# A change to a kernel

A Trainium2 kernel in raw Bass for eight cores. Each change is traced through the code before it is run; then its result is given, and at the end why.

## The reference

~~~python
import jax, jax.numpy as jnp
from jax import lax
import numpy as np
D_MODEL = 2048
BATCH = 8
SEQ = 2048
DEPTH = 4
CHUNK = 64
QBLK = 128
EPS = 1e-6
A_HEADS = 8
A_NOPE = 128
A_ROPE = 64
A_VDIM = 128
A_QLORA = 512
A_KVLORA = 256
ROPE_THETA = 10000.0
B_HEADS = 8
B_HDIM = 128
B_PREV = 8
B_BAND = (B_PREV + 1) * CHUNK
REL_CLIP = 128
SG_WIDTH = D_MODEL
SG_GROUPS = 8
SG_LEN = 128
A_WIDTH = A_HEADS * A_VDIM
B_WIDTH = B_HEADS * B_HDIM
AB_WIDTH = A_WIDTH + B_WIDTH
AB_IN = A_QLORA + A_KVLORA + A_ROPE + 3 * B_WIDTH + AB_WIDTH
N_EVEN = (DEPTH + 1) // 2
N_ODD = DEPTH // 2
kernel_name = "hybrid_mla_bandattn_gmlp_sandwich_adaln"
def rmsnorm(x, g):
    xf = x.astype(jnp.float32)
    y = xf * lax.rsqrt(jnp.mean(xf * xf, axis=-1, keepdims=True) + EPS)
    return y.astype(x.dtype) * g
def layernorm(x, g, b):
    xf = x.astype(jnp.float32)
    mu = jnp.mean(xf, axis=-1, keepdims=True)
    var = jnp.mean(jnp.square(xf - mu), axis=-1, keepdims=True)
    return ((xf - mu) * lax.rsqrt(var + EPS)).astype(x.dtype) * g + b
def rope(x, pos):
    half = x.shape[-1] // 2
    freqs = ROPE_THETA ** (-jnp.arange(half, dtype=jnp.float32) / half)
    ang = pos[:, None] * freqs[None, :]
    cos = jnp.cos(ang)[:, None, :].astype(x.dtype)
    sin = jnp.sin(ang)[:, None, :].astype(x.dtype)
    x1, x2 = x[..., :half], x[..., half:]
    return jnp.concatenate([x1 * cos - x2 * sin, x1 * sin + x2 * cos], axis=-1)
def chunk_causal_attention(q, k, v):
    bsz, s_len, h, dk = q.shape
    nb = s_len // QBLK
    scale = dk ** -0.5
    qb = q.reshape(bsz, nb, QBLK, h, dk).swapaxes(0, 1)
    kchunk = jnp.arange(s_len) // CHUNK
    def one(args):
        qi, i = args
        s = jnp.einsum('bqhd,bkhd->bhqk', qi, k, preferred_element_type=jnp.float32) * scale
        qchunk = (i * QBLK + jnp.arange(QBLK)) // CHUNK
        mask = kchunk[None, :] <= qchunk[:, None]
        p = jax.nn.softmax(jnp.where(mask, s, -jnp.inf), axis=-1)
        return jnp.einsum('bhqk,bkhd->bqhd', p.astype(v.dtype), v)
    o = lax.map(one, (qb, jnp.arange(nb)))
    return o.swapaxes(0, 1).reshape(bsz, s_len, h, v.shape[-1])
def chunk_band_attention(q, k, v, rel_table):
    bsz, s_len, h, d = q.shape
    nc = s_len // CHUNK
    scale = d ** -0.5
    pad = ((0, 0), (B_PREV * CHUNK, 0), (0, 0), (0, 0))
    kp = jnp.pad(k, pad)
    vp = jnp.pad(v, pad)
    rel = (B_PREV * CHUNK + jnp.arange(CHUNK))[:, None] - jnp.arange(B_BAND)[None, :]
    bias = rel_table[:, jnp.clip(rel, -REL_CLIP, REL_CLIP) + REL_CLIP].astype(jnp.float32)
    def one(i):
        qi = lax.dynamic_slice_in_dim(q, i * CHUNK, CHUNK, axis=1)
        kb = lax.dynamic_slice_in_dim(kp, i * CHUNK, B_BAND, axis=1)
        vb = lax.dynamic_slice_in_dim(vp, i * CHUNK, B_BAND, axis=1)
        s = jnp.einsum('bqhd,bkhd->bhqk', qi, kb, preferred_element_type=jnp.float32) * scale + bias[None]
        valid = (i - B_PREV) * CHUNK + jnp.arange(B_BAND) >= 0
        p = jax.nn.softmax(jnp.where(valid[None, None, None, :], s, -jnp.inf), axis=-1)
        return jnp.einsum('bhqk,bkhd->bqhd', p.astype(vb.dtype), vb)
    o = lax.map(one, jnp.arange(nc))
    return o.swapaxes(0, 1).reshape(bsz, s_len, h, d)
def mla_band_mixer(h, w_in, g_q, w_uq, g_kv, w_ukv, rel_table, w_out, pos):
    bsz, s_len, _ = h.shape
    z = h @ w_in
    o1 = A_QLORA
    o2 = o1 + A_KVLORA
    o3 = o2 + A_ROPE
    o4 = o3 + B_WIDTH
    o5 = o4 + B_WIDTH
    o6 = o5 + B_WIDTH
    cq, ckv, kr, bq, bk, bv, gate = jnp.split(z, [o1, o2, o3, o4, o5, o6], axis=-1)
    q = (rmsnorm(cq, g_q) @ w_uq).reshape(bsz, s_len, A_HEADS, A_NOPE + A_ROPE)
    q = jnp.concatenate([q[..., :A_NOPE], rope(q[..., A_NOPE:], pos)], axis=-1)
    kv = (rmsnorm(ckv, g_kv) @ w_ukv).reshape(bsz, s_len, A_HEADS, A_NOPE + A_VDIM)
    kr = rope(kr[:, :, None, :], pos)
    k = jnp.concatenate([kv[..., :A_NOPE], jnp.broadcast_to(kr, (bsz, s_len, A_HEADS, A_ROPE))], axis=-1)
    oa = chunk_causal_attention(q, k, kv[..., A_NOPE:]).reshape(bsz, s_len, A_WIDTH)
    shp = (bsz, s_len, B_HEADS, B_HDIM)
    ob = chunk_band_attention(bq.reshape(shp), bk.reshape(shp), bv.reshape(shp), rel_table)
    ob = ob.reshape(bsz, s_len, B_WIDTH)
    y = jnp.concatenate([oa, ob], axis=-1) * jax.nn.silu(gate)
    return y @ w_out
def spatial_gating_mixer(h, w_in, ln_g, ln_b, w_s, b_s, w_out):
    bsz, s_len, _ = h.shape
    u, v, gate = jnp.split(h @ w_in, 3, axis=-1)
    v = layernorm(v, ln_g, ln_b)
    n = s_len // SG_LEN
    dg = SG_WIDTH // SG_GROUPS
    v = v.reshape(bsz, n, SG_LEN, SG_GROUPS, dg)
    cpos = jnp.arange(SG_LEN) // CHUNK
    mask = cpos[None, :] <= cpos[:, None]
    ws = jnp.where(mask[None], w_s, jnp.zeros((), w_s.dtype))
    sv = jnp.einsum('gij,bnjgd->bnigd', ws, v) + b_s.T[:, :, None]
    y = u * sv.reshape(bsz, s_len, SG_WIDTH) * jax.nn.silu(gate)
    return y @ w_out
def setup_inputs(seed: int = 0) -> dict:
    key = jax.random.key(seed)
    ks = jax.random.split(key, 20)
    f32 = jnp.float32
    nrm = lambda k, shp, s: jax.random.normal(k, shp, f32) * s
    return {
        "x": nrm(ks[0], (BATCH, SEQ, D_MODEL), 1.0),
        "c": nrm(ks[1], (BATCH, D_MODEL), 1.0),
        "w_mod": nrm(ks[2], (DEPTH, D_MODEL, 3 * D_MODEL), 0.5 * D_MODEL ** -0.5),
        "b_mod": nrm(ks[3], (DEPTH, 3 * D_MODEL), 0.01),
        "g_pre": 1.0 + nrm(ks[4], (DEPTH, D_MODEL), 0.05),
        "g_post": 1.0 + nrm(ks[5], (DEPTH, D_MODEL), 0.05),
        "ab_w_in": nrm(ks[6], (N_EVEN, D_MODEL, AB_IN), D_MODEL ** -0.5),
        "a_g_q": 1.0 + nrm(ks[7], (N_EVEN, A_QLORA), 0.05),
        "a_w_uq": nrm(ks[8], (N_EVEN, A_QLORA, A_HEADS * (A_NOPE + A_ROPE)), A_QLORA ** -0.5),
        "a_g_kv": 1.0 + nrm(ks[9], (N_EVEN, A_KVLORA), 0.05),
        "a_w_ukv": nrm(ks[10], (N_EVEN, A_KVLORA, A_HEADS * (A_NOPE + A_VDIM)), A_KVLORA ** -0.5),
        "b_rel_bias": nrm(ks[11], (N_EVEN, B_HEADS, 2 * REL_CLIP + 1), 0.5),
        "ab_w_out": nrm(ks[12], (N_EVEN, AB_WIDTH, D_MODEL), AB_WIDTH ** -0.5),
        "sg_w_in": nrm(ks[13], (N_ODD, D_MODEL, 3 * SG_WIDTH), D_MODEL ** -0.5),
        "sg_ln_g": 1.0 + nrm(ks[14], (N_ODD, SG_WIDTH), 0.05),
        "sg_ln_b": nrm(ks[15], (N_ODD, SG_WIDTH), 0.01),
        "sg_w_s": nrm(ks[16], (N_ODD, SG_GROUPS, SG_LEN, SG_LEN), 0.5 * SG_LEN ** -0.5),
        "sg_b_s": 1.0 + nrm(ks[17], (N_ODD, SG_GROUPS, SG_LEN), 0.05),
        "sg_w_out": nrm(ks[18], (N_ODD, SG_WIDTH, D_MODEL), SG_WIDTH ** -0.5),
    }
def reference(x, c, w_mod, b_mod, g_pre, g_post, ab_w_in, a_g_q, a_w_uq, a_g_kv, a_w_ukv,
              b_rel_bias, ab_w_out, sg_w_in, sg_ln_g, sg_ln_b, sg_w_s, sg_b_s, sg_w_out):
    pos = jnp.arange(x.shape[1], dtype=jnp.float32)
    cs = jax.nn.silu(c)
    for l in range(DEPTH):
        mod = cs @ w_mod[l] + b_mod[l]
        shift, scale, gate = jnp.split(mod[:, None, :], 3, axis=-1)
        h = rmsnorm(x, g_pre[l]) * (1 + scale) + shift
        i = l // 2
        if l % 2 == 0:
            y = mla_band_mixer(h, ab_w_in[i], a_g_q[i], a_w_uq[i], a_g_kv[i], a_w_ukv[i],
                               b_rel_bias[i], ab_w_out[i], pos)
        else:
            y = spatial_gating_mixer(h, sg_w_in[i], sg_ln_g[i], sg_ln_b[i], sg_w_s[i],
                                     sg_b_s[i], sg_w_out[i])
        x = x + gate * rmsnorm(y, g_post[l])
    return x
~~~

## The kernel

This version passes the check below. Parts that the changes do not touch are left out, as marked.

~~~python
import numpy as np
from contextlib import ExitStack
import concourse.bass as bass
import concourse.mybir as mybir
from concourse.bass_utils import run_bass_kernel_spmd
F32 = mybir.dt.float32
BF16 = mybir.dt.bfloat16
AF = mybir.ActivationFunctionType
ALU = mybir.AluOpType
S = 2048
D = 2048
DEPTH = 4
# ... lines 13 to 34 left out
class Prog:
    NS = 16
    def __init__(self, nc, es):
        self.nc = nc
        self.sem = {e: es.enter_context(nc.semaphore("s_" + e)) for e in CE}
# ... lines 40 to 48 left out
        self.pend = {e: ([], [], []) for e in CE}
# ... lines 50 to 74 left out
    def op(self, eng, fn, r=(), w=(), wp=(), sig=True, dma=False):
# ... lines 76 to 79 left out
        wp = [u for t in wp for u in (t, *t.al)]
        mine = ()
        if eng != "pe":
            xs = [t for t in (*r, *w, *wp) if t.psum]
# ... lines 84 to 96 left out
        else:
            xs = ()
# ... lines 99 to 174 left out
def build(depth=DEPTH):
# ... lines 176 to 178 left out
        return nc.dram_tensor(name, list(shape), dt, kind="ExternalInput").ap()
    def dscr(name, shape, dt):
        return nc.dram_tensor(name, list(shape), dt).ap()
    x_in = din("x", [S, D])
# ... lines 183 to 206 left out
    XS = [dscr("XA", [S, D], F32), dscr("XB", [S, D], F32)]
# ... lines 208 to 210 left out
    with es:
        def sb(name, shape, dt):
            return es.enter_context(nc.sbuf_tensor(name, list(shape), dt))
        RG = [sb("RG0", [128, 32800], BF16), sb("RG1", [128, 32800], BF16)]
        G = [RG[r][:, 0:32768].rearrange("p (k t) -> p k t", t=2048) for r in range(2)]
        W = sb("W", [128, 16384], BF16)
        R = sb("R", [128, 11 * 2048 + 32], BF16)
# ... lines 218 to 220 left out
        st = sb("st", [128, 64], F32)
# ... lines 222 to 233 left out
        V_t = [cut_toks(516 * i, 516 * (i + 1)) for i in range(8)]
        GX_t = [Tok("GX%d" % i) for i in range(2)]
        PS_t = [Tok("PS%d" % i, psum=True) for i in range(8)]
# ... lines 237 to 241 left out
        X_t = {id(XS[0]): [Tok("XA%d" % i) for i in range(16)], id(XS[1]): [Tok("XB%d" % i) for i in range(16)],
# ... lines 243 to 245 left out
        def gt(r, ks, ts_):
            return [GT[r][k][t] for k in ks for t in ts_]
        T16 = range(16)
        def Rb(a, n):
            x = 32 if a >= 24 else 0
            assert a >= 24 or a + n <= 24
            return R[:, a * 512 + x:(a + n) * 512 + x]
        def Rf(a, n):
            return Rb(a, n).bitcast(F32)
        def RT(a, n):
            ks = []
            for k in range(a, a + n):
                if 16 <= k < 24:
                    ks += cut_toks(512 * (k - 16), 512 * (k - 15))
                else:
                    ks.append(Rt[k])
            return list(dict.fromkeys(ks))
# ... lines 263 to 268 left out
        def bank(b):
            return PS[:, b * 512:(b + 1) * 512]
# ... lines 271 to 275 left out
        def act(o, i, func, r, w=(), wp=(), bias=None, scale=None, accum=None):
            kw = {}
            if bias is not None:
                kw["bias"] = bias
            if scale is not None:
                kw["scale"] = scale
            if accum is not None:
                kw["accum_out"] = accum
            P.op("act", lambda e: e.activation(out=o, in_=i, func=func, **kw), r=r, w=w, wp=wp)
        def ts(eng, o, i, s1, s2, op0, op1, r, w=(), wp=()):
# ... lines 286 to 289 left out
        def stt(eng, o, i0, sc, i1, op0, op1, r, w=(), wp=()):
            P.op(eng, lambda e: e.scalar_tensor_tensor(o, i0, sc, i1, op0, op1), r=r, w=w, wp=wp)
        def tt(eng, o, i0, i1, op, r, w=(), wp=()):
            P.op(eng, lambda e: e.tensor_tensor(o, i0, i1, op), r=r, w=w, wp=wp)
        def cp(eng, o, i, r, w=(), wp=()):
            P.op(eng, lambda e: e.tensor_copy(o, i), r=r, w=w, wp=wp)
        def recip(o, i, r, w=(), wp=()):
            P.op("dve", lambda e: e.reciprocal(o, i), r=r, w=w, wp=wp)
        def mset(eng, o, val, w=(), wp=()):
            P.op(eng, lambda e: e.memset(o, val), w=w, wp=wp)
        def dma(q, o, i, r=(), w=(), wp=()):
            P.op(q, lambda e: e.dma_start(out=o, in_=i), r=r, w=w, wp=wp, dma=True)
# ... lines 302 to 308 left out
        def newst():
            si = rr["st"] % 8
            rr["st"] += 1
            return si * 8, [st_t[si]]
        def tile(t):
            return slice(t * 128, (t + 1) * 128)
        def rstd_of(c, s_, n, k=0):
            act(st[:, c + k + 1:c + k + 2], st[:, c + k:c + k + 1], AF.Sqrt, r=s_, w=s_, bias=EPS, scale=1.0 / n)
            recip(st[:, c + k + 2:c + k + 3], st[:, c + k + 1:c + k + 2], r=s_, w=s_)
            return st[:, c + k + 2:c + k + 3]
        def wload(view, src, toks):
            dma("pool", view, src.rearrange("(k p) c -> p k c", p=128), w=toks)
        def strip_rows(v):
            return v.rearrange("(j c) -> j c", c=512).unsqueeze(1).to_broadcast([4, 32, 512])
        class Mods:
            def __init__(self, thirds, nkc, bufs, hl, hlt, rt, rtt, lag):
                self.lag, self.clock, self.at = lag, 0, []
                self.hl, self.hlt = hl, hlt
                self.loads = [(th, j, kc) for th in thirds for j in range(4) for kc in range(0, 16, nkc)]
                self.nkc, self.bufs, self.rt, self.rtt = nkc, bufs, rt, rtt
                self.nl = 0
                self.nop = 0
                self.pend = None
                self.row = None
                self.total = len(self.loads) * nkc
            def left(self):
                return self.total - self.nop + (1 if self.pend or self.row else 0)
            def load(self):
                if self.nl < len(self.loads) and self.nl < self.nop // self.nkc + len(self.bufs):
                    (l, k), j, kc = self.loads[self.nl]
                    buf, toks = self.bufs[self.nl % len(self.bufs)]
                    c0 = k * 2048 + j * 512
                    wload(buf.rearrange("p (k c) -> p k c", c=512), w_mod[l, kc * 128:(kc + self.nkc) * 128, c0:c0 + 512], toks)
# ... lines 342 to 348 stand in the diff
                n = self.nop // self.nkc
                (l, k), j, kc = self.loads[n]
                q = self.nop % self.nkc
                kc += q
                buf, toks = self.bufs[n % len(self.bufs)]
                if j == 0 and kc == 8:
                    dma("sp", self.rt, strip_rows(b_mod[l, k * 2048:(k + 1) * 2048]), w=self.rtt)
                w = buf[:, q * 512:(q + 1) * 512]
                sc = ccol_t[:, kc:kc + 1]
                if kc == 0:
                    ts("dve", acc[:], w, sc, None, ALU.mult, None, r=toks + [c_t], w=[acc_t])
                else:
                    stt("dve", acc[:], w, sc, acc[:], ALU.mult, ALU.add, r=toks + [c_t, acc_t], w=[acc_t])
                self.nop += 1
                if kc == 15:
                    self.pend = ((l, k), j)
                    self.ready = False
                return True
            def prep(self):
                if self.pend is None or self.ready:
                    return False
                self.ready = True
                hi, lo = self.hl[:, 0:512], self.hl[:, 512:1024]
                cp("dve", hi, acc[:], r=[acc_t], w=self.hlt)
                tt("dve", lo, acc[:], hi, ALU.subtract, r=[acc_t] + self.hlt, wp=self.hlt)
                return True
# ... lines 375 to 387 left out
            def finish(self):
                if self.row is None or self.clock < self.row[2]:
                    return False
                l, k, _ = self.row
                self.row = None
                rt, rtt = self.rt, self.rtt
                if k == 1:
                    stt("dve", rt, rt, 1.0, acc[:], ALU.add, ALU.mult, r=[acc_t] + rtt, w=rtt)
                elif k == 2:
                    tt("dve", rt, rt, acc[:], ALU.mult, r=[acc_t] + rtt, w=rtt)
                dma("sp", MODROW[l, k].rearrange("(j c) -> j c", c=512), rt[0:128:32, :], r=rtt, w=[MR_t[l][k]])
                return True
        def rep_row(v):
            return v.unsqueeze(0).to_broadcast([128, v.shape[0]])
        def consts():
            dma("sp", ccol_t[:], ccol[:, :], wp=[c_t])
            dma("sp", crep_t[:], crep[:, :], wp=[c_t])
# ... lines 405 to 408 left out
        def b3(v):
            return v.rearrange("p (a b) -> p a b", b=256)
        def xbuf(t, hx):
            k = (t + 2) % 3
            if k == 2:
                return b3(Wf(16, 8)), WT(16, 8)
            if hx is None:
                return b3(Rf(24 + 8 * k, 8)), RT(24 + 8 * k, 8)
            return G[hx][:, 8 * k:8 * k + 8, 1024:1536].bitcast(F32), gt(hx, range(8 * k, 8 * k + 8), range(8, 12))
        def htbuf(t):
            k, a = HT_[t % 2]
            return (Rb(a, 4), RT(a, 4)) if k == "R" else (Wb(a, 4), WT(a, 4))
        def load_ab(l):
            dma("sp", Rf(A_KB, 8), rep_row(MODROW[l, 1]), r=[MR_t[l][1]], w=RT(A_KB, 8))
            dma("sp", Rf(B_KB, 8), rep_row(MODROW[l, 0]), r=[MR_t[l][0]], w=RT(B_KB, 8))
        def h_scale(x, xt, ht, htt):
            c, s_ = newst()
            act(b3(ht), x, AF.Square, r=xt, w=s_ + htt, accum=st[:, c:c + 1])
            rs = rstd_of(c, s_, D)
            stt("dve", x, x, rs, b3(Rf(A_KB, 8)), ALU.mult, ALU.mult, r=xt + s_ + RT(A_KB, 8), w=xt)
# ... lines 429 to 439 stand in the diff
                pt = PS_t[bs:bs + 4]
                x, xt = xbuf(t, hx)
                c, s_ = newst()
                act(G[yr][:, :, tile(t)], ps.rearrange("p (k c) -> p k c", c=128), AF.Square, r=pt, w=s_ + gt(yr, T16, [t]), accum=st[:, c:c + 1])
                rs = rstd_of(c, s_, D)
                stt("dve", ps, ps, rs, Rf(0, 8), ALU.mult, ALU.mult, r=s_ + RT(0, 8), w=pt)
                tt("dve", x, x, b3(ps), ALU.add, r=pt + xt, w=xt)
                dma("sp", b3(Xnext[tile(t), :]), x, r=xt, w=[X_t[id(Xnext)][t]])
            def chain_b(t):
                x, xt = xbuf(t, hx)
# ... lines 450 to 467 stand in the diff
                else:
                    if t >= 1:
                        chain_b(t - 1)
                        if t + 2 < 16:
                            loadx(t + 2)
            if not last:
                chain_b(15)
        def out_mm(yr, wout, t, cg, n, ym):
            b = 4 * (t % 2) + cg
            wv, wt = wout(cg, n)
            mm(bank(b), G[yr][:, ym[n], tile(t)], wv, n == 0, n == 15, r=[GT[yr][ym[n]][t]] + wt, w=[PS_t[b]], sig=(n == 15))
        YC = [0, 1, 2, 3, 4, 5, 6, 8, 9, 7, 10, 11, 12, 13, 14, 15]
        def load_lowrank_rows(i):
            dma("sp", Wf(28, 2), rep_row(a_g_q[i]), w=WT(28, 2))
            dma("sp", Wf(30, 1), rep_row(a_g_kv[i]), w=WT(30, 1))
        def load_lowrank_rest(i):
            wload(Wb(0, 10).rearrange("p (k c) -> p k c", c=320), ab_w_in[i, :, 512:832], WT(0, 10))
            for kc in range(4):
                dma("pool", Wb(12 + kc, 1).rearrange("p (h c) -> p h c", c=64),
                    a_w_uq[i, kc * 128:(kc + 1) * 128, :].rearrange("p (h c) -> p h c", c=192)[:, :, 128:192], w=WT(12 + kc, 1))
        def cq_tile(t, hr, yr, wcq, wcqt, late=None, split=None):
            b = nb() if split is None else split
# ... lines 490 to 492 left out
            sgt = gt(yr, [ch], range(4 * q, 4 * q + 4))
# ... lines 494 to 499 left out
            def rest():
                c, s_ = newst()
                act(sg, bank(b), AF.Square, r=[PS_t[b]], w=s_ + sgt, accum=st[:, c:c + 1])
                rs = rstd_of(c, s_, 512)
# ... lines 504 to 514 left out
        def ckv_pass(hr, yr):
            Y = G[yr]
# ... lines 517 to 526 left out
            def ckv(t):
# ... lines 528 to 532 left out
                c, s_ = newst()
# ... lines 534 to 536 left out
                act(tmp, bank(b)[:, 0:256], AF.Square, r=[PS_t[b]], w=s_ + tmt, accum=st[:, c:c + 1])
                rs = rstd_of(c, s_, 256)
                tt("dve", tmp[:, 0:64], kr, RC[:, cs], ALU.mult, r=[PS_t[b]] + RT(0, 4), w=tmt)
                tt("dve", tmp[:, 64:128].rearrange("p (a c) -> p a c", c=32), swap(kr.rearrange("p (a c) -> p a c", c=32)),
                   RS[:, cs].rearrange("p (a c) -> p a c", c=32), ALU.mult, r=[PS_t[b]] + RT(4, 4), wp=tmt)
                stt("dve", sv[:, 512:768], bank(b)[:, 0:256], rs, Wf(30, 1), ALU.mult, ALU.mult, r=[PS_t[b]] + s_ + WT(30, 1), wp=svt)
                both = sv[:, 768:1024].rearrange("p (a c) -> p a c", c=64)[:, 0:4:3, :]
                tt("pool", both, tmp[:, 0:64].unsqueeze(1).to_broadcast([128, 2, 64]), tmp[:, 64:128].unsqueeze(1).to_broadcast([128, 2, 64]), ALU.add,
                   r=tmt, wp=svt)
            def qr(t):
# ... lines 547 to 551 left out
                m1, m1t, m2, m2t = Rf(a1, 2), RT(a1, 2), Rf(a2, 2), RT(a2, 2)
                cs = slice(t * 64, (t + 1) * 64)
                pv = bank(b).rearrange("p (h c) -> p h c", c=64)
                tt("dve", m1.rearrange("p (h c) -> p h c", c=64), pv, RC[:, cs].unsqueeze(1).to_broadcast([128, 8, 64]), ALU.mult,
                   r=[PS_t[b]] + RT(0, 4), w=m1t)
                pw = bank(b).rearrange("p (h a c) -> p h a c", a=2, c=32)[:, :, ::-1, :]
                tt("dve", m2.rearrange("p (h a c) -> p h a c", a=2, c=32), pw,
                   RS[:, cs].rearrange("p (a c) -> p a c", c=32).unsqueeze(1).to_broadcast([128, 8, 2, 32]), ALU.mult,
                   r=[PS_t[b]] + RT(4, 4), w=m2t)
                tt("pool", sv[:, 0:512], m1, m2, ALU.add, r=m1t + m2t, wp=svt)
                dmaT(Y[:, 4:12, tile(t)], sv, r=svt, w=gt(yr, range(4, 12), [t]))
# ... lines 563 to 569 stand in the diff
            ROPE_C = [4, 5, 6, 7]
            yc = YC
            def ldg(n):
                a = 16 + 8 * (n % 2) if n < 8 else 16 + 4 * (n % 2)
# ... lines 574 to 585 left out
            def ldtb(m):
                a = 24 + 2 * (m % 2)
                v = Rf(a, 2)[:, 0:384]
                dma("sp", v, tb43[i, m], w=RT(a, 2))
                ts("dve", v, v, crep_t[:, i * 8 + m:i * 8 + m + 1], 128.0 ** 0.5, ALU.subtract, ALU.mult, r=RT(a, 2) + [c_t], w=RT(a, 2))
            SB, FB, OB = 2, 0, 5
            fb = {"busy": None, "last": 1}
# ... lines 593 to 618 left out
            def group(items, done):
                st_ = {}
                fs = []
# ... lines 622 to 649 left out
            def gate_fill(n, tg):
# ... lines 651 to 653 left out
                for j in range(4):
                    for kc in range(16):
                        def f(b, last, t=4 * tg + j, j=j, kc=kc):
                            mm(bank(b)[:, j * 128:(j + 1) * 128], H[:, kc, tile(t)], wv[:, kc, :], kc == 0, kc == 15,
                               r=gt(hr, [kc], [t]) + WT(a, 4), w=[PS_t[b]], sig=last)
                        items.append((f, 0.26))
                def done(b):
                    ta = 36 + 2 * (gk["k"] % 2)
                    gk["k"] += 1
                    th, tht = Rf(ta, 2), RT(ta, 2)
                    act(th, bank(b), AF.Tanh, r=[PS_t[b]], w=tht, scale=0.5)
                    later.append([3, b, lambda: stt("dve", Y[:, yc[n], tgs(tg)], th, 1.0, bank(b), ALU.add, ALU.mult, r=[PS_t[b]] + tht,
                                                    w=gt(yr, [yc[n]], range(4 * tg, 4 * tg + 4))), (n, tg)])
                    gate_done.add((n, tg))
# ... lines 668 to 672 left out
            def vbuf(n):
                p = n % 2
                if n >= 8 and (n - 8) % 4 < 2:
                    c0 = 14 * 2048 + 2064 * p
                    lin = gt(yr, [14, 15], T16) + [GX_t[yr]]
                    def vt(t):
                        o = 2064 * p + 129 * t
                        return lin[o // 128:(o + 128) // 128 + 1]
                    return RG[yr][:, c0:c0 + 2064].rearrange("p (t d) -> p t d", d=129), vt
                c0 = 8192 + 2064 * p
                return R[:, c0:c0 + 2064].rearrange("p (t d) -> p t d", d=129), lambda t: V_t[4 * p + t // 4]
# ... lines 684 to 690 stand in the diff
                    if which == "q":
                        wv, wt, nkc, rhs = Wb(wa + 4, 1).rearrange("p (k c) -> p k c", c=128), WT(wa + 4, 1), 4, rhs_cq
                    else:
                        wv, wt, nkc, rhs = Wb(wa + 5, 1).rearrange("p (k c) -> p k c", c=256)[:, :, 0:128], WT(wa + 5, 1), 2, rhs_ckv
# ... lines 695 to 705 stand in the diff
                items = []
                for j in range(4):
                    for kc in range(2):
                        def f(b, last, j=j, kc=kc):
                            t = 4 * tg + j
                            lv, lt = Y[:, 8 + kc, tile(t)], gt(yr, [8 + kc], [t])
# ... lines 712 to 718 stand in the diff
                items = []
                for j in range(2):
                    for kc in range(16):
                        def f(b, last, j=j, kc=kc):
                            t = 2 * t2 + j
                            mm(bank(b)[:, j * 256:(j + 1) * 256], H[:, kc, tile(t)], wv[:, kc, :], kc == 0, kc == 15,
                               r=gt(hr, [kc], [t]) + WT(24, 8), w=[PS_t[b]], sig=last)
                        items.append((f, 0.55))
                def done(b):
                    for x in range(2):
                        vv, vt = vbuf(8 + 2 * p + x)
                        o = vv[:, 2 * t2:2 * t2 + 2, 0:128]
                        i_ = bank(b).rearrange("p (j x d) -> p j x d", x=2, d=128)[:, :, x, :]
                        w = list(dict.fromkeys(vt(2 * t2) + vt(2 * t2 + 1)))
                        if x == 0:
                            act(o, i_, AF.Copy, r=[PS_t[b]], wp=w)
                        else:
                            cp("dve", o, i_, r=[PS_t[b]], wp=w)
                return group(items, done)
            def pause(c):
                return [(lambda: None, c)]
# ... lines 740 to 746 stand in the diff
                if n == 7:
                    return g[0] + g[1] + g[2] + g[3] + pause(3) + [(lambda: ldv(0), 0.0), (lambda: (twos(8), twos(9)), 0.0)] + fill_b(8)
                q = [qk_fill(n + 1, "q", tg) for tg in range(4)]
                k = [qk_fill(n + 1, "k", tg) for tg in range(4)]
                v = [va_fill(n + 1, tg) for tg in range(4)]
# ... lines 752 to 756 left out
            def fill_b(n):
                m = n - 8
                fs = []
                if m % 2 == 1:
                    for t2 in range(4, 8):
                        fs += vb_fill(m // 2, t2)
                    if m < 7:
                        fs.append((lambda: ldv(m // 2 + 1), 0.0))
                for tg in range(4):
                    fs += qk_fill(n, "q", tg) + qk_fill(n, "k", tg)
                    if m % 2 == 0 and m:
                        fs += vb_fill(m // 2, tg)
                    fs += gate_fill(n, tg)
                    if n == 15:
                        fs.append((lambda tg=tg: load_wout(tg), 0.0))
# ... lines 772 to 775 left out
            def fill_out():
                fs = []
# ... lines 778 to 852 left out
            def pv_stage(x):
                n, g, idx, nt, (kt, c0, c1, kind) = jobs[x]
                pt, ptt = ptb(x)
                vv, vt = vbuf(n)
                for j in range(c0 // 128, c1 // 128):
                    b = obank(n, g, j // 2)
                    o = bank(b)[:, (j % 2) * 129:(j % 2) * 129 + 129]
                    last = idx == qlast[n, g, j]
# ... lines 861 to 933 left out
            for x in range(nj + LA):
                if x < nj:
                    n = jobs[x][0]
                    if n != cur[0]:
# ... lines 938 to 945 left out
                            ldg(8)
                        if 7 <= n < 14:
                            ldg(n + 2)
                        if 7 <= n < 15:
# ... lines 950 to 955 stand in the diff
                    fq["hj"] += 1
                    pump(n, jobs[x][2], jobs[x][3])
                    poll(n, fq["hj"])
# ... lines 959 to 971 left out
        def wv_load(i, cg):
            a = 16 * (cg % 2)
            wload(Wb(a, 16).rearrange("p (k c) -> p k c", c=512), sg_w_in[i, :, 2048 + cg * 512:2048 + (cg + 1) * 512], WT(a, 16))
        def odd_layer(i, l, hr, mods, next_wcq):
            yr = 1 - hr
            H, Y = G[hr], G[yr]
            w_in = sg_w_in[i]
            BST = Rf(6, 2)
# ... lines 980 to 1022 left out
            def v_tile(cg, t):
# ... lines 1024 to 1028 left out
                s_, stt_ = tmpb()
                act(s_, bank(b), AF.Copy, r=[PS_t[b]], w=stt_)
                dma("sp", VR[tile(t), cg * 512:(cg + 1) * 512], s_, r=stt_, wp=[VR_t[t]])
# ... lines 1032 to 1044 left out
                dma("sp", Rf(a, 8), VR[tile(t), :], r=[VR_t[t]], w=RT(a, 8))
# ... lines 1046 to 1051 left out
            def mix(t):
                va = 24 + 4 * (t % 2)
                for q in range(4):
# ... lines 1055 to 1062 left out
                    for fc in fcs:
                        j = fc - 4 * q
                        src = bank(b)[:, j * 128:(j + 1) * 128]
# ... lines 1066 to 1086 left out
            def unit(fc, tg):
                u, ut, g, gtt = pair_views(fc // 2)
                cs = slice((fc % 2) * 128, (fc % 2 + 1) * 128)
                rs = slice(tg * 512, (tg + 1) * 512)
                bg = nb()
                bu = nb()
                for b, wv, wt in ((bg, g, gtt), (bu, u, ut)):
                    for kc in range(16):
                        mm(bank(b), wv[:, kc, cs], H[:, kc, rs], kc == 0, kc == 15, r=gt(hr, [kc], range(4 * tg, 4 * tg + 4)) + wt, w=[PS_t[b]], sig=(kc == 15))
# ... lines 1096 to 1099 left out
                if nd:
                    yv = Y[:, fc, tg * 512:tg * 512 + nd * 128]
                    yt = gt(yr, [fc], range(4 * tg, 4 * tg + nd))
                    tt("pool", sg[:, 0:nd * 128], sg[:, 0:nd * 128], yv, ALU.mult, r=sgt + yt, w=sgt)
                tt("dve", Y[:, fc, rs], bank(bu), sg, ALU.mult, r=[PS_t[bu]] + sgt, w=gt(yr, [fc], ts_))
                ug_done.add((fc, tg))
            state = {"mix": 0, "w": 0}
            M = Mods(mods, 2, [(Rb(8 + 2 * k, 2), RT(8 + 2 * k, 2)) for k in range(7)], Rb(22, 2), RT(22, 2), Rf(42, 2), RT(42, 2), 4)
            def pump(p, s, second=False):
                early = p < 3
                if not (early or p >= 6):
                    return
                M.clock += 1
                if (p, s) >= (0, 2):
                    for _ in range(1 if early else 2):
# ... lines 1115 to 1128 stand in the diff
                if not early or M.nl < 32:
                    M.load()
            def next_weights(p):
                if p + 1 < 4:
                    wv_load(i, p + 1)
                elif p + 1 < 12:
# ... lines 1135 to 1139 left out
            for p in range(12):
# ... lines 1141 to 1143 left out
                for s in range(steps):
# ... lines 1145 to 1160 left out
                    else:
# ... lines 1162 to 1177 left out
                        if state["mix"] < 16:
                            t = state["mix"]
# ... lines 1180 to 1184 left out
                            state["mix"] += 1
                    pump(p, s)
                if p == 2:
                    if M.pend is not None:
                        M.fin(nb())
                    M.clock += M.lag
                    M.finish()
                    assert M.nop == M.nkc * M.nl
            assert not M.left(), M.left()
        def startup():
            hr, yr = 0, 1
            H = G[hr]
            consts()
            ident = Rf(0, 1)[:, 0:128]
            dma("sp", ident, ident_in[:, :], w=RT(0, 1))
            mc = Rf(1, 1)[:, 0:48]
            dma("sp", mc, mcol[:, :], w=RT(1, 1))
            csc = Rb(2, 1)[:, 0:16]
# ... lines 1203 to 1210 stand in the diff
            junk, jt = Rb(4, 4), RT(4, 4)
            mq = [(j, third, h) for j in range(4) for third in (1, 0) for h in range(2)]
            def mbuf(k):
                j = k % 8
                if j < 4:
                    c, q = 8 * (j % 2), 2 + j // 2
                    return H[:, c:c + 8, q * 512:(q + 1) * 512], gt(hr, range(c, c + 8), range(4 * q, 4 * q + 4))
                v, toks = (Rb(8 * (j - 3), 8), RT(8 * (j - 3), 8)) if j < 6 else (Wb(8 * (j - 6), 8), WT(8 * (j - 6), 8))
                return v.rearrange("p (k c) -> p k c", c=512), toks
            def mod_load(k):
                j, third, h = mq[k]
                buf, toks = mbuf(k)
                c0 = third * 2048 + j * 512
                wload(buf, w_mod[0, h * 1024:(h + 1) * 1024, c0:c0 + 512], toks)
            def cols(k):
                j, third, h = mq[k]
                buf, toks = mbuf(k)
# ... lines 1228 to 1232 left out
                if h:
                    sl = slice(4 * j, 4 * j + 4)
                    o = (A if third else B)[:, sl]
                    tt("dve", o, bank(7)[:, c0:c0 + 4], mc[:, c0:c0 + 4], ALU.add, r=[PS_t[7]] + RT(1, 1), wp=[ab_tok[third]])
                    if third:
# ... lines 1238 to 1248 stand in the diff
            def turn(p, j):
                b = ev["banks"][ev["k"] % len(ev["banks"])]
                for q in range(2):
                    kc = 2 * j + q
# ... lines 1253 to 1259 stand in the diff
                    o = H[:, kc, p * 256:(p + 1) * 256]
                    i_ = bank(b)[:, q * 256:(q + 1) * 256]
                    w = gt(hr, [kc], [2 * p, 2 * p + 1])
                    if ev["k"] % 2:
                        act(o, i_, AF.Identity, r=[PS_t[b]] + ab_tok, w=w, bias=B[:, kc:kc + 1], scale=A[:, kc:kc + 1])
                    else:
                        ts("dve", o, i_, A[:, kc:kc + 1], B[:, kc:kc + 1], ALU.mult, ALU.add, r=[PS_t[b]] + ab_tok, w=w)
                ev["k"] += 1
            def cq(t, b):
                return cq_tile(t, hr, yr, WCQ, lambda kc: RT(28 + kc, 1), split=b)
# ... lines 1270 to 1273 left out
            for t in range(NF):
                loadx(t)
            load_lowrank_rows(0)
            for t in range(NF):
                scale(t)
            first = [cq(t, t) for t in range(NF)]
            for j in range(4):
                for k in range(4 * j, 4 * j + 4):
# ... lines 1282 to 1287 stand in the diff
                    turn(p, 2 * j + 1)
                    if j < 3:
                        for t in (2 * p, 2 * p + 1):
                            for _ in range(2):
                                first[t][0].pop(0)()
                for t in range(NF):
                    while len(first[t][0]) > 12 - 4 * j:
                        first[t][0].pop(0)()
# ... lines 1296 to 1306 stand in the diff
            for p in range(3, 9):
                c0 = cq(2 * p - 2, 6) if p > 3 else None
                c1 = cq(2 * p - 1, 7) if p > 3 else None
                for j in range(8):
# ... lines 1311 to 1316 left out
                        for _ in range(4):
                            c[0].pop(0)()
                        if not c[0]:
                            c[1]()
# ... lines 1321 to 1326 stand in the diff
            startup()
            Xcur = x_in
            hr = 0
            for l in range(depth):
                yr = 1 - hr
                i = l // 2
                last = l + 1 == depth
                Xnext = out if last else XS[(l + 1) % 2]
                if l % 2 == 0:
                    mods = ([(l, 2)] + ([] if last else [(l + 1, 1)]), [] if last else [(l + 1, 0)])
                    if l:
                        late = []
                        rr["bank"] = 0
                        for t in range(16):
                            cq_tile(t, hr, yr, G[yr][:, :, 1536:2048], lambda kc: gt(yr, [kc], range(12, 16)), late)
                        for f in late:
                            f()
                        dma("sp", Rf(0, 4), ropec[:, :], w=RT(0, 4))
# ... lines 1345 to 1354 stand in the diff
                    if not last:
                        def nw(r):
                            wload(G[r][:, :, 1536:2048], ab_w_in[i + 1, :, 0:512], gt(r, T16, range(12, 16)))
                    odd_layer(i, l, hr, mods, nw)
                    if not last:
                        load_lowrank_rows(i + 1)
                    def wo(cg, n):
                        if cg < 2:
                            return G[hr][:, n, cg * 512:(cg + 1) * 512], gt(hr, [n], range(4 * cg, 4 * cg + 4))
                        if cg == 2:
                            return Rb(24 + n, 1), RT(24 + n, 1)
                        return Wb(n, 1), WT(n, 1)
                    boundary(l, yr, range(16), wo, (3, 2, 0, 1), Xcur, Xnext, last, odd=True)
                    if not last:
                        load_lowrank_rest(i + 1)
                hr = yr
                Xcur = Xnext
        whole()
        fin_ = {}
        for t in X_t[id(out)]:
            _merge(fin_, t.w)
        P.stream["sp"].append((fin_, None, None))
# ... lines 1377 to 1451 left out
~~~

## The check

Each version is built for the chip and then run in the instruction-level simulator with its race detector on. The run must end, and the outputs must be finite and agree with the reference within bounds. A version can fail by a data race, a semaphore race, a deadlock, NaN or inf, wrong values, a read of memory that it has not written, or a refusal by the build. The simulator fills memory that was never written with NaN and refuses most reads of bytes that still belong to an earlier tile.

## Change 1, to the kernel above

~~~diff
--- before.py
+++ after.py
@@ -342,7 +342,9 @@
                     self.nl += 1
                     self.at.append(self.clock)
             def op(self):
-                if self.pend is not None or self.row is not None or self.nop == self.total or self.nop // self.nkc >= self.nl:
+                if self.row is not None or self.nop == self.total or self.nop // self.nkc >= self.nl:
+                    return False
+                if self.pend is not None and (not self.ready or self.pend[1] == 3 or self.nop % 16 == 15):
                     return False
                 if self.clock < self.at[self.nop // self.nkc] + self.lag:
                     return False
@@ -429,11 +431,13 @@
         def h_shift(x, xt, ht, htt, hr, t):
             tt("dve", b3(ht), x, b3(Rf(B_KB, 8)), ALU.add, r=xt + RT(B_KB, 8), w=htt)
             dmaT(G[hr][:, :, tile(t)], ht, r=htt, w=gt(hr, T16, [t]))
-        def boundary(l, yr, ym, wout, corder, Xcur, Xnext, last, begun=None, odd=False):
+        def load_tile(t, hx, Xcur):
+            x, xt = xbuf(t, hx)
+            dma("sp", x, b3(Xcur[tile(t), :]), r=[X_t[id(Xcur)][t]], w=xt)
+        def boundary(l, yr, ym, wout, corder, Xcur, Xnext, last, begun=None, odd=False, mid=None):
             hx = 1 - yr if odd else None
             def loadx(t):
-                x, xt = xbuf(t, hx)
-                dma("sp", x, b3(Xcur[tile(t), :]), r=[X_t[id(Xcur)][t]], w=xt)
+                load_tile(t, hx, Xcur)
             def chain_a(t):
                 bs = 4 * (t % 2)
                 ps = PS[:, bs * 512:(bs + 4) * 512]
@@ -450,18 +454,41 @@
                 ht, htt = htbuf(t)
                 h_scale(x, xt, ht, htt)
                 h_shift(x, xt, ht, htt, yr, t)
-            loadx(0)
+            def chain_last(t):
+                bs = 4 * (t % 2)
+                x, xt = xbuf(t, hx)
+                c, s_ = newst()
+                for k, cg in enumerate(corder):
+                    for n in range(16):
+                        out_mm(yr, wout, t, cg, n, ym)
+                    act(Rb(40 + cg, 1), bank(bs + cg), AF.Square, r=[PS_t[bs + cg]], w=RT(40 + cg, 1), wp=s_, accum=st[:, c + k:c + k + 1])
+                tt("dve", st[:, c:c + 2], st[:, c:c + 2], st[:, c + 2:c + 4], ALU.add, r=s_, w=s_)
+                tt("dve", st[:, c + 4:c + 5], st[:, c:c + 1], st[:, c + 1:c + 2], ALU.add, r=s_, w=s_)
+                rs = rstd_of(c + 4, s_, D)
+                for cg in range(4):
+                    b = bs + cg
+                    xv = x[:, 2 * cg:2 * cg + 2, :]
+                    stt("dve", bank(b), bank(b), rs, Rf(0, 8)[:, cg * 512:(cg + 1) * 512], ALU.mult, ALU.mult, r=s_ + RT(0, 8), w=[PS_t[b]])
+                    tt("dve", xv, xv, b3(bank(b)), ALU.add, r=[PS_t[b]] + (xt if cg == 0 else []), w=xt if cg == 0 else (), wp=xt if cg else ())
+                    dma("sp", b3(Xnext[tile(t), cg * 512:(cg + 1) * 512]), xv, r=xt, wp=[X_t[id(Xnext)][t]])
+            if odd:
+                loadx(0)
             dma("sp", Rf(0, 8), rep_row(MODROW[l, 2]), r=[MR_t[l][2]], w=RT(0, 8))
             loadx(1)
-            loadx(2)
-            if not last:
-                load_ab(l + 1)
             for t in range(16):
-                bs = 4 * (t % 2)
+                if last and t == 15:
+                    chain_last(t)
+                    break
                 for cg in corder:
                     for n in range(begun.get(cg, 0) if begun and t == 0 else 0, 16):
                         out_mm(yr, wout, t, cg, n, ym)
                 chain_a(t)
+                if t == 0:
+                    loadx(2)
+                    if not last:
+                        load_ab(l + 1)
+                if t == 3 and mid is not None:
+                    mid()
                 if last:
                     if t + 3 < 16:
                         loadx(t + 3)
@@ -563,7 +590,7 @@
             for t in range(16):
                 ckv(t)
                 qr(t)
-        def even_layer(i, l, hr, mods, lowrank, wout):
+        def even_layer(i, l, hr, mods, lowrank, wout, first_x):
             yr = 1 - hr
             H, Y = G[hr], G[yr]
             w_in = ab_w_in[i]
@@ -684,7 +711,7 @@
             def twos(n):
                 vv, vt = vbuf(n)
                 mset("dve", vv[:, :, 128:129], 2.0, w=list(dict.fromkeys(x for t in T16 for x in vt(t))))
-            def qk_fill(n, which, tg):
+            def qk_fill(n, which, tg, eng="dve"):
                 a = qbuf(n) if which == "q" else kbuf(n)
                 if n < 8:
                     wa = 16 + 8 * (n % 2)
@@ -695,11 +722,10 @@
                 else:
                     wa = 4 * (n % 2) + (0 if which == "q" else 8)
                     wv, wt, nkc, rhs = Wb(wa, 4).rearrange("p (k c) -> p k c", c=128), WT(wa, 4), 16, rhs_h
-                eng = "dve"
                 def done(b):
                     evac(eng, Rb(a, 4)[:, tgs(tg)], b, slice(0, 512), RT(a + tg, 1))
                 return proj(nkc, wv, wt, rhs, tg, done)
-            def va_fill(n, tg):
+            def va_fill(n, tg, eng="dve"):
                 wa = 16 + 8 * (n % 2)
                 wv = Wb(wa + 5, 1).rearrange("p (k c) -> p k c", c=256)[:, :, 128:256]
                 vv, vt = vbuf(n)
@@ -712,7 +738,11 @@
                             mm(bank(b)[:, j * 128:(j + 1) * 128], lv, wv[:, kc, :], kc == 0, kc == 1, r=lt + WT(wa + 5, 1), w=[PS_t[b]], sig=last)
                         items.append((f, 0.35))
                 def done(b):
-                    cp("dve", vv[:, 4 * tg:4 * tg + 4, 0:128], bank(b).rearrange("p (t d) -> p t d", d=128), r=[PS_t[b]], wp=V_t[4 * (n % 2) + tg])
+                    o, i_ = vv[:, 4 * tg:4 * tg + 4, 0:128], bank(b).rearrange("p (t d) -> p t d", d=128)
+                    if eng == "act":
+                        act(o, i_, AF.Copy, r=[PS_t[b]], wp=V_t[4 * (n % 2) + tg])
+                    else:
+                        cp("dve", o, i_, r=[PS_t[b]], wp=V_t[4 * (n % 2) + tg])
                 return group(items, done)
             def vb_fill(p, t2):
                 wv = Wb(24, 8).rearrange("p (k c) -> p k c", c=256)
@@ -740,7 +770,7 @@
             def fill_pre():
                 fs = []
                 for tg in range(4):
-                    fs += qk_fill(0, "q", tg) + qk_fill(0, "k", tg) + va_fill(0, tg)
+                    fs += qk_fill(0, "q", tg, "act") + qk_fill(0, "k", tg) + va_fill(0, tg, "act" if tg < 2 else "dve")
                 return fs
             def fill_a(n):
                 g = [gate_fill(n, tg) for tg in range(4)]
@@ -950,6 +980,7 @@
                             ldtb(n + 1 - 8)
                         if n == 15:
                             flush(lambda e: True)
+                            first_x()
                         fq.update(fl=fill_a(n) if n < 8 else fill_b(n + 1) if n < 15 else fill_out(), em=0.0, n=n, hj=0)
                         fq["tot"] = sum(c for _, c in fq["fl"])
                     s_stage(x)
@@ -1115,14 +1146,15 @@
                         M_load(early)
                 if (p, s) < (0, 8):
                     return
-                if M.finish() or M.prep():
+                if M.finish():
+                    return
+                if M.prep():
+                    state["w"] = 0
                     return
                 if M.pend is not None:
                     state["w"] += 1
-                    if state["w"] >= (1 if early else 2):
+                    if state["w"] >= (6 if early else 4):
                         M.fin(nb())
-                        state["w"] = 0
-                    return
                 for _ in range(2 if early else 3):
                     M.op()
             def M_load(early):
@@ -1203,8 +1235,15 @@
             cp("dve", csc, ccol_t[:], r=[c_t], w=RT(2, 1))
             xs = {}
             for t in range(16):
-                k = (6, 7)[t] if t < 2 else (t - 2) % 6
-                xs[t] = (RG[yr][:, k * 4096:(k + 1) * 4096].bitcast(F32), gt(yr, [2 * k, 2 * k + 1], T16))
+                if 8 <= t < 10:
+                    c = 8 * (t - 8)
+                    xs[t] = (H[:, c:c + 8, 1536:2048].bitcast(F32), gt(hr, range(c, c + 8), range(12, 16)))
+                elif 10 <= t < 12:
+                    a = 8 * (t - 9)
+                    xs[t] = (b3(Rf(a, 8)), RT(a, 8))
+                else:
+                    k = (6, 7)[t] if t < 2 else t - 2 if t < 8 else t - 12
+                    xs[t] = (b3(RG[yr][:, k * 4096:(k + 1) * 4096].bitcast(F32)), gt(yr, [2 * k, 2 * k + 1], T16))
             NF = 6
             A, B = ab_t[:, 0:16], ab_t[:, 16:32]
             WCQ = Rb(28, 16).rearrange("p (k c) -> p k c", c=512)
@@ -1238,11 +1277,11 @@
                         stt("dve", o, o, 1.0, mc[:, 32 + 4 * j:36 + 4 * j], ALU.add, ALU.mult, r=[ab_tok[1]] + RT(1, 1), w=[ab_tok[1]])
             def loadx(t, after=()):
                 x, xt = xs[t]
-                dma("sp", x, x_in[tile(t), :], r=[X_t[id(x_in)][t]] + list(after), w=xt)
+                dma("sp", x, b3(x_in[tile(t), :]), r=[X_t[id(x_in)][t]] + list(after), w=xt)
             def scale(t):
                 x, xt = xs[t]
                 c, s_ = newst()
-                act(junk, x, AF.Square, r=xt, w=s_ + jt, accum=st[:, c:c + 1])
+                act(b3(junk), x, AF.Square, r=xt, w=s_ + jt, accum=st[:, c:c + 1])
                 rs = rstd_of(c, s_, D)
                 ts("dve", x, x, rs, None, ALU.mult, None, r=xt + s_, w=xt)
             ev = {"k": 0, "banks": (6, 7)}
@@ -1253,7 +1292,7 @@
                     for i in range(2):
                         x, xt = xs[2 * p + i]
                         o = bank(b)[:, (2 * q + i) * 128:(2 * q + i + 1) * 128]
-                        src = x[:, kc * 128:(kc + 1) * 128]
+                        src = x[:, kc // 2, (kc % 2) * 128:(kc % 2 + 1) * 128]
                         P.op("pe", lambda e, o=o, src=src: e.transpose(o, src, ident), r=xt + RT(0, 1), w=[PS_t[b]], sig=(q == 1 and i == 1))
                 for q in range(2):
                     kc = 2 * j + q
@@ -1282,6 +1321,8 @@
                     cols(k)
                     if k + 8 < 16:
                         mod_load(k + 8)
+                    if k in (12, 13):
+                        loadx(k - 2)
                 for p in range(NF // 2):
                     turn(p, 2 * j)
                 for p in range(NF // 2):
@@ -1296,11 +1337,10 @@
                     if j == 3:
                         first[t][1]()
                 if j == 2:
-                    loadx(6, mbuf(13)[1][:1])
-                    loadx(7, mbuf(14)[1][:1])
-            for t in range(8, 12):
-                loadx(t)
-            load_lowrank_rest(0)
+                    loadx(6, mbuf(14)[1][:1])
+                    loadx(7, mbuf(15)[1][:1])
+                    loadx(8)
+                    loadx(9)
             scale(6)
             scale(7)
             ev.update(k=0, banks=range(6))
@@ -1321,6 +1361,8 @@
                 if p < 5:
                     loadx(2 * p + 6)
                     loadx(2 * p + 7)
+                if p == 5:
+                    load_lowrank_rest(0)
             dma("sp", Rf(0, 4), ropec[:, :], w=RT(0, 4))
             dma("sp", Rf(4, 4), ropes[:, :], w=RT(4, 4))
         def whole():
@@ -1345,10 +1387,8 @@
                         dma("sp", Rf(4, 4), ropes[:, :], w=RT(4, 4))
                     def wo(cg, n):
                         return G[hr][:, n, cg * 512:(cg + 1) * 512], gt(hr, [n], range(4 * cg, 4 * cg + 4))
-                    begun = even_layer(i, l, hr, mods, lambda: ckv_pass(hr, yr), wo)
-                    if not last:
-                        wv_load(i, 0)
-                    boundary(l, yr, YC, wo, (0, 1, 2, 3), Xcur, Xnext, last, begun)
+                    begun = even_layer(i, l, hr, mods, lambda: ckv_pass(hr, yr), wo, lambda: load_tile(0, None, Xcur))
+                    boundary(l, yr, YC, wo, (0, 1, 2, 3), Xcur, Xnext, last, begun, mid=None if last else lambda: wv_load(i, 0))
                 else:
                     mods = [(l, 2)] + ([] if last else [(l + 1, 1), (l + 1, 0)])
                     nw = None
~~~

### Trace

**Step 1. Hunks in order.**
- `Mods.op`: accumulation may go on while `pend` is set, under three conditions. Touches `acc`.
- `load_tile` is split out of `loadx`; `boundary` gains `mid`.
- `chain_last(15)` replaces the tail of the last layer: banks 4..7, `Rb(40..43)`, `st` columns c..c+6, four output DMAs. `loadx(0)` runs only if `odd`; `loadx(2)` and `load_ab` move behind `chain_a(0)`; `mid()` runs at t=3.
- `even_layer` takes `first_x`, called when n becomes 15. It writes W units 16..23.
- `qk_fill`/`va_fill` gain `eng`; `fill_pre` sends some evacuations to ACT.
- Odd `pump`: `fin` comes at w=6 or 4, and ops continue meanwhile.
- Startup: x tiles 8..15 get new homes in H, R and RG; views become 3-D; `load_lowrank_rest(0)` moves to p==5.
- `whole`: `wv_load(i, 0)` becomes `mid`.

**Step 2. Can `op` destroy a sum not yet consumed?** At kc 15 `pend` is set and `ready=False`, so `op` returns. `prep` copies `acc` into `hi` and `lo` with `r=[acc_t]`. The next kc=0 op is a DVE write of `acc` with `w=[acc_t]`, behind those reads. `finish` needs `acc` as the norm row, and it follows a j of 3; `self.pend[1] == 3` blocks ops before `fin`, and `self.row is not None` blocks them after. A second group could overwrite `pend` at kc=15, but `self.nop % 16 == 15` stops it there. `nop % 16` equals kc, because loads run over kc inside j. The `b_mod` load into `rt` is at j=0, kc=8, whose predecessor group has j=3 and so is finished. The body of `fin` is left out; whether it reads `acc` for j<3 is unseen, but the existence of `hl` fits its not doing so.

**Step 3. Does `assert M.nop == M.nkc * M.nl` at p==2 still hold?** Early loads stop at 32, which is 64 ops. Old pace per group: 8 steps of two ops, one prep, one fin, so 10. New pace: 8 steps for the first group, then prep plus 8 steps, because six pending steps perform 12 ops and `fin` comes in the sixth. That is 8+9+9+9=35 steps against the old 38 for all ops. The loads keep up: one per step, seven buffers, so a load is at least 6 steps old against a lag of 4. The last group has j=3 and may reach the end of p==2 pending; `if M.pend is not None: M.fin(nb())` and the clock bump cover it. Late: 6 op steps, then 7 per group, and for j=3 prep plus 4 steps. One third costs 6+21+5=32 plus lag, against 36 plus lag. `assert not M.left()` gets easier. `w` is not cleared at `fin`, but `prep` clears it before the next count.

**Step 4. Is tile 0's early load overwritten?** `xbuf(0, None)`: k=2, `Wf(16, 8)`, units 16..23. Gate weights sit at `16+4*(n%2)`: head 14 at 16, head 15 at 20. Gate 15 is filled by `fill_b(15)`, queued while n is 14. At n==15 `flush` runs, then `first_x()`, and the DMA carries `WT(16,8)`. `ldg(n + 2)` stops at n=13, so no later gate load. Q/K weights use units 0..15, the V weights 24..31. `load_wout` feeds `wo`, which reads `G[hr]`. The buffers of the even layer's `Mods` are in left-out lines, so that part stays unseen. The source is X of the current layer, with `r=[X_t[id(Xcur)][t]]`.

**Step 5. Boundary order.** Non-last: t=0 runs `chain_a(0)`, then `loadx(2)` and `load_ab`. The first use of A and B is `chain_b(0)` at t=1. `loadx(2)` goes to k=1, first read at t=2. At t=1 `loadx(3)` reuses k=2 after `chain_b(0)`. Last layer: t=0 loads 2 then 3, the latter into k=2 after `chain_a(0)`; at t=12 `loadx(15)` goes to k=2. In `mid`, `wv_load(i,0)` fills W 0..15 at t=3. Does the boundary write there afterwards? It did not before either: the load formerly preceded the whole boundary and had to survive it. The consumer is `odd_layer`, later.

**Step 6. `chain_last(15)`.** Banks 4..7, while tile 14 is in banks 0..3. The Square of bank bs+cg runs while matmuls fill the next bank; its own bank is guarded by `r=[PS_t[bs + cg]]`. The Trainium skill's PSUM page makes any two engines on one bank and quadrant an error; here the scale `stt` has `w=[PS_t[b]]` and so follows the ACT read. Scratch `Rb(40..43)`: `wo` holds 24..39 for cg 2, W 0..15 for cg 3, and R ends at 44*512+32. Four accumulators c..c+3 are partial writes; the adds name `r=s_`. Pair sum, then c+4, and `rstd_of(c + 4, ...)` uses c+5 and c+6, within the eight columns. For x: cg 0 waits on the load through `r=xt`; cg 1..3 follow on DVE, with `wp=xt`. Each DMA has `r=xt`. Four DMAs are `wp` on the output token; the same pattern serves `VR_t`, and `_merge(fin_, t.w)` gathers the writers. Each DVE operation takes at most one PSUM tensor input, fp32 out.

**Step 7. Startup homes.** x8 and x9 lie in H columns 1536:2048, rows 0..7 and 8..15. `mbuf` has k%8 of 2 and 3 there; the last are k=10, 11, read by `cols` at j==2. `loadx(8)` and `loadx(9)` come after that loop. `turn(p)` writes columns p*256, so only p=6 and 7 reach 1536, while x8 and x9 are read at p=4. x10 takes `Rf(8,8)` and x11 `Rf(16,8)`, the bytes of mbuf 12 and 13; `if k in (12, 13)` stands behind `cols(k)`. No mod load follows, as k+8<16 fails. Rope tables and `junk` use units 0..7, `WCQ` 28..43.
x6, x7: slots 4, 5. x12, x13 load at p=3 into slots 0, 1, last held by x2, x3, consumed at p=1. x14, x15 load at p=4 into slots 2, 3, freed at p=2. Every slot is a subset of 0..5, as before. Lines 504 to 514 (`cq_tile`'s output) are left out.

**Step 8. Views.** `H[...].bitcast(F32)` is [128,8,256]; `b3` of 2048 fp32 is the same. kc=5 gives `x[:, 2, 128:256]`, flat 640..767, equal to the old slice. `b3(junk)` matches in shape. The new `after` tokens, mbuf 14 and 15, belong to loads issued at j=0 and 1, so the waits are satisfiable.

**Step 9. Low-rank weights and ACT evacuation.** `load_lowrank_rest(0)` at p==5 writes W 0..9 and 12..15; mbuf 14 and 15 were read at j=3, and the consumer is `ckv_pass`. ACT copies PSUM to bf16 in SBUF, which is legal. `evac` is left out, but it takes the engine as an argument.

**Step 10. Weighing.** No printed line gives a fault. The riskiest new access is tile 0's load into W 16..23 during head 15; `WT(16, 8)`, and `ldg` ending at n=13, close it except for the unseen even-layer `Mods` buffers. Next come x10 and x11 in R, closed by the order after `cols(k)`. The forecast is that the version should pass.

Verdict before the run: it passes the check (chance of passing: 82 in 100).

### Result

The version passed the check.

## Why change 1 passed

A near version produced NaN or inf:

~~~text
NonfiniteError: R has 36 nan elements, 0.2197265625%
~~~

From that version to this one:

~~~diff
--- before.py
+++ after.py
@@ -1322,4 +1322,6 @@
                     if k + 8 < 16:
                         mod_load(k + 8)
+                    if k in (12, 13):
+                        loadx(k - 2)
                 for p in range(NF // 2):
                     turn(p, 2 * j)
@@ -1338,6 +1340,6 @@
                     loadx(6, mbuf(14)[1][:1])
                     loadx(7, mbuf(15)[1][:1])
-                    for t in range(8, 12):
-                        loadx(t)
+                    loadx(8)
+                    loadx(9)
             scale(6)
             scale(7)
~~~

The bytes most easily broken are `Rf(8, 8)` and `Rf(16, 8)`. Tiles 10 and 11 of x now load there, and `mbuf(12)` and `mbuf(13)` (`Rb(8, 8)`, `Rb(16, 8)`) hold modulation weights there until `cols(12)` and `cols(13)` at j == 3. `if k in (12, 13): loadx(k - 2)` stands after `cols(k)`, so each DMA, with `w=xt`, is ordered behind the last read. No later weight load comes, since `k + 8 < 16` fails.

The near version issued `loadx(10)` and `loadx(11)` at the end of j == 2. The tokens then ordered `cols(12)` and `cols(13)` after the overwrite, so they read fp32 x as bf16 weights. This is a wrong program order, not a race.

The message fits: 36 of 16,384 elements is exactly 0.2197265625%, a 128 by 128 read of R. Low halves of fp32 words taken as bf16 have an all-ones exponent about once in 256. Half the elements are such halves, so about 32 are expected. The message names only R; the reader is likely `cols(12)`, whose matmul lines are left out. The deciding rule comes from the code: a buffer may be refilled only after its last reader is issued.

On a chip. No chip run of this version is shown, and a pass in the simulator leaves that open.

The trace in hindsight. The forecast was right. Step 7 decided it with "stands behind `cols(k)`", though Step 10 ranked tile 0's load in W above it. Step 8 is false: "belong to loads issued at j=0 and 1"; `mod_load(14)` and `mod_load(15)` follow k = 6 and 7, both at j = 1. Step 7's "Every slot is a subset of 0..5" holds for the tiles it lists but not for all tiles: x0 and x1 take slots 6 and 7, as before. Neither affects the verdict. Recounts of Step 3 hold: 35 against 38, 32 against 36. Step 5 closed `mid` partly on the passing code having survived an earlier load. Steps 2, 4, 7 and 9 touched left-out lines (`fin`, the even `Mods` buffers, `cq_tile`, `evac`); the pass settles these for the simulator only.

To carry over. When a prefetch is moved into a buffer that still holds staged weights, find the last call that reads those weights and check that the new load is issued after it, because token tracking keeps whatever order the code writes.
